# A change to a kernel

A Trainium2 kernel in raw Bass. Each change is traced through the code before it is run; then its result is given, and at the end why.

## The inputs

From the reference program:

~~~python
D_MODEL = 1024
BATCH = 1
SEQ = 512
DEPTH = 1
DEC_BATCH = 8
DEC_SEQ = 4
PAST_LEN = 2048
PAGE_SIZE = 128
SSD_HEADS = 8
SSD_HEAD_DIM = 64
SSD_INNER = SSD_HEADS * SSD_HEAD_DIM
SSD_GROUPS = 2
SSD_STATE = 128
SSD_CONV = 4
SSD_CHUNK = 128
CONV_DIM = SSD_INNER + 2 * SSD_GROUPS * SSD_STATE
ATT_HEADS = 8
ATT_HEAD_DIM = 64
ATT_INNER = ATT_HEADS * ATT_HEAD_DIM
IDX_HEADS = 8
IDX_DIM = 64
TOPK_MAX = 256
Q_BLOCK = 128
N_BUCKETS = 32
MAX_DISTANCE = 128
MEM_TOKENS = 256
MEM_HEADS = 4
MEM_HEAD_DIM = 128
MEM_INNER = MEM_HEADS * MEM_HEAD_DIM
PEER_HEADS = 8
PEER_KEYS = 128
PEER_EXPERTS = PEER_KEYS * PEER_KEYS
PEER_HALF = 128
PEER_QDIM = 2 * PEER_HALF
PEER_TOPK = 16
PEER_BLOCK = 128
MIX_WIDTH = SSD_INNER + ATT_INNER
IN_SPLITS = (SSD_INNER, CONV_DIM, SSD_HEADS, ATT_INNER, ATT_INNER, ATT_INNER, IDX_HEADS * IDX_DIM, IDX_DIM, IDX_HEADS)
IN_COLS = sum(IN_SPLITS)
ALPHA = (2.0 * DEPTH) ** 0.25
BETA = (8.0 * DEPTH) ** -0.25
LN_EPS = 1e-5
~~~

The reference program's inputs, by name, type and shape:

~~~text
x_prompt: float32 [1, 512, 1024]
mem_prompt: float32 [1, 256, 1024]
x_sample: float32 [8, 4, 1024]
cache_k: float32 [161, 128, 8, 64]
cache_v: float32 [161, 128, 8, 64]
cache_kidx: float32 [161, 128, 64]
cache_mem_k: float32 [8, 256, 4, 128]
cache_mem_v: float32 [8, 256, 4, 128]
state_ssm: float32 [8, 8, 64, 128]
state_conv: float32 [8, 3, 1024]
page_table: int32 [8, 16]
w_in: float32 [1024, 3664]
conv_w: float32 [4, 1024]
conv_b: float32 [1024]
dt_bias: float32 [8]
a_log: float32 [8]
d_skip: float32 [8]
ssd_norm_w: float32 [512]
rel_bias: float32 [32, 8]
w_out: float32 [1024, 1024]
ln1_g: float32 [1024]
ln1_b: float32 [1024]
w_cq: float32 [1024, 512]
w_ck: float32 [1024, 512]
w_cv: float32 [1024, 512]
w_co: float32 [512, 1024]
ln2_g: float32 [1024]
ln2_b: float32 [1024]
peer_wq: float32 [1024, 2048]
peer_subkeys: float32 [8, 2, 128, 128]
peer_u: float32 [16384, 1024]
peer_v: float32 [16384, 1024]
ln3_g: float32 [1024]
ln3_b: float32 [1024]
~~~

## The kernel

This version passes the check below. Parts that the changes do not touch are left out, as marked.

~~~python
import itertools
from contextlib import ExitStack
import numpy as np
import concourse.bass as bass
from concourse import mybir
F32 = mybir.dt.float32
F32R = mybir.dt.float32r
I32 = mybir.dt.int32
U32 = mybir.dt.uint32
ALU = mybir.AluOpType
ACT = mybir.ActivationFunctionType
AX_X = mybir.AxisListType.X
P = 128
D = 1024
# ... lines 15 to 20 left out
STILE = NTILE - 1
# ... lines 22 to 29 left out
PH, NKEYS, TOPK = 8, 128, 16
# ... lines 31 to 63 left out
class Ctx:
# ... lines 65 to 71 left out
    def keep(self, stack, name, shape, side="left"):
        return stack.enter_context(self.nc.sbuf_tensor(name, shape, F32, side=side))
# ... lines 74 to 98 left out
def pick_rounds(c, link, sc, t, first, end):
    V, nk, last = c.nc.vector, (t + 1) * P, min(256, SEQ // 4) // 8
    for i in range(first, end):
# ... lines 102 to 105 left out
def load_kidx(c, eng, first, end, arrived):
    for n in range(first, min(end, NB * NPAGE)):
# ... lines 108 to 112 left out
def stage_front(c):
# ... lines 114 to 116 left out
    with ExitStack() as es:
        def sb(name, shape, dt=F32):
            return es.enter_context(nc.sbuf_tensor(name, shape, dt))
# ... lines 120 to 191 left out
        def slot(name):
# ... lines 193 to 195 left out
        with nc.Block() as block:
# ... lines 197 to 251 left out
            def _(pe):
                def take(name):
                    if at[name] >= 2:
                        pe.wait_ge(f["emptied"], at[name] - 1)
                    return slot(name)
# ... lines 257 to 343 left out
                def outputs(t):
# ... lines 345 to 359 left out
                    elif t:
# ... lines 361 to 469 left out
            def _(act):
# ... lines 471 to 476 left out
                def conv_input(j):
                    src = slot(("x", j, 0))
                    empty(("x", j, 0), [(convin_p[:, j, 3:3 + HALF], src[:, 0:HALF])])
                    src, n = slot(("x", j, 1)), SEQ - HALF
# ... lines 481 to 490 left out
                def gate(t):
# ... lines 492 to 495 left out
                    nc.scalar.activation(z[0:n, t], slot(("z", t))[0:n], ACT.Silu).then_inc(f["emptied"], 1)
                def value(t):
                    empty(("v", t), [(c.v[0:rows(t), t], slot(("v", t))[0:rows(t)])])
                def halves(kind, j, dst):
                    for q in range(2):
                        empty((kind, j, q), [(dst[:, q * HALF:(q + 1) * HALF], slot((kind, j, q))[:, 0:HALF])])
                def memory(j):
# ... lines 503 to 506 left out
                    empty(("mem", j), [(c.mkT[:, j] if j < MH else mvT[:, j % 2], slot(("mem", j))[:, 0:MEM])])
                def memory_rows(j):
                    dst = (mko if j < MH else c.mv)[:, :, (j % MH) * P:(j % MH + 1) * P]
                    empty(("memrow", j), [(dst, slot(("memrow", j))[:, 0:MEM].rearrange("p (m n) -> p m n", m=2))])
                def conv_rows(i):
                    empty(("crow", i), [(crow[:, i * 512:(i + 1) * 512], slot(("crow", i))[0:NROWS])])
                def key_rows(j):
# ... lines 514 to 516 left out
                    empty(("krow", j), [(krow[0:n, j % 3], slot(("krow", j))[0:n])])
# ... lines 518 to 543 left out
                src = slot(("small",))
# ... lines 545 to 556 left out
                empty(("bias",), [(bias_row[:], slot(("bias",))[0:H, 0:3 * P])])
# ... lines 558 to 807 left out
def stage_attention(c):
# ... lines 809 to 812 left out
    NKC = PAST // 512
# ... lines 814 to 820 left out
    with ExitStack() as es:
        def sb(name, shape, dt=F32):
            return es.enter_context(nc.sbuf_tensor(name, shape, dt))
# ... lines 824 to 830 left out
        LS = sb("logitsS", [P, 2, NKEY])
# ... lines 832 to 868 left out
        def slot(n):
# ... lines 870 to 872 left out
        def unit(kind, i, b):
            return (kind * 2 * NST + i) * HB + b
        def used(i):
            return (z["log_mm"], i + 1 + i // NST) if i < 2 * NST else (v_used, i - 2 * NST + 1)
        def load_units(eng, parity, first, end):
            for n in range(first + parity, end, 2):
# ... lines 879 to 883 left out
                elif n >= 4:
                    eng.wait_ge(z["idx_mm"], 2 * (NKC + 1))
                for j in range(UP):
                    at = (g * HB + b) * NPAGE + q * UP + j
                    page = eng.value_load(pt[0:1, at:at + 1], min_val=0, max_val=src.shape[0] - 1)
                    eng.dma_start(slot(n)[:, j * 512:(j + 1) * 512],
# ... lines 890 to 892 left out
        with nc.Block() as block:
# ... lines 894 to 905 left out
            def _(pe):
# ... lines 907 to 985 left out
                def k_step(i):
# ... lines 987 to 998 left out
                    for b in range(HB):
                        pe.wait_ge(*arrived(unit(0, i, b)))
                    for k in range(4):
                        for b in range(HB):
                            kk = slot(unit(0, i, b)).rearrange("p (j k n) -> p k j n", j=UP, k=4)
# ... lines 1004 to 1022 left out
                def sample_masks(g):
# ... lines 1024 to 1029 left out
                    for q in range(NKC + 1):
                        n, part = g * (NKC + 1) + q, min(q, NKC - 1)
# ... lines 1032 to 1034 left out
                        nc.tensor.matmul(bank[((7, 3), (6, 5))[g][q % 2]][:, 0:w], exp_rows[part * NS:(part + 1) * NS, g],
                                         mskS[part * NS:(part + 1) * NS, at:at + w], start=True,
# ... lines 1037 to 1049 left out
                def v_step(i):
# ... lines 1051 to 1053 left out
                    for b in range(HB):
                        pe.wait_ge(*arrived(unit(1, i, b)))
                    for j in range(UP):
                        for b in range(HB):
                            ins = nc.tensor.matmul(bank[7 - g][b * HT:(b + 1) * HT, :],
                                                   PTS[:, q * UP + j, b * HT:(b + 1) * HT],
                                                   slot(unit(1, i, b))[:, j * 512:(j + 1) * 512],
# ... lines 1061 to 1200 left out
            def _(dve):
# ... lines 1202 to 1235 left out
                def last_rounds(first, end):
                    pick_rounds(c, link, c.sc_last[:], STILE - 1, first, end)
# ... lines 1238 to 1274 left out
                def sample_rounds(first, end):
                    for i in range(first, end):
# ... lines 1277 to 1309 left out
                def mask_logits(g):
                    for q in range(NKC + 1):
# ... lines 1312 to 1314 left out
                        part = LS[:, g, q * 512:q * 512 + w]
                        link(V.tensor_tensor_reduce(out=part, in0=part, in1=bank[((7, 3), (6, 5))[g][q % 2]][:, 0:w], scale=-1.0,
# ... lines 1317 to 1352 left out
def stage_mix_memory(c):
# ... lines 1354 to 1356 left out
    with ExitStack() as es:
        def sb(name, shape, dt=F32):
            return es.enter_context(nc.sbuf_tensor(name, shape, dt))
# ... lines 1360 to 1386 left out
        with nc.Block() as block:
# ... lines 1388 to 1554 left out
            def _(act):
                used = itertools.count(1)
                def sqrt(st, i, pre, done):
                    act.wait_ge(pre, i + 1)
                    nc.scalar.activation(st[0:rows(i), 14:15], st[0:rows(i), 14:15], ACT.Sqrt).then_inc(done, 1)
# ... lines 1560 to 1715 left out
class Router:
# ... lines 1717 to 1725 left out
    def part(self, x, found, head, res, part):
        V, link, b = self.V, self.link, self.c.route
        i16, gi = found
        i = head % BATCH
        if part == 0:
            self.top16(b.v16[:, 0], i16[:, i, 0], x[:, 0:NKEYS])
        elif part == 1:
            self.top16(b.v16[:, 1], i16[:, i, 1], x[:, NKEYS:2 * NKEYS])
            link(V.tensor_tensor(b.cand[:].rearrange("p (a b) -> p a b", a=TOPK),
                                 b.v16[:, 0].unsqueeze(2).to_broadcast([P, TOPK, TOPK]),
                                 b.v16[:, 1].unsqueeze(1).to_broadcast([P, TOPK, TOPK]), ALU.add))
        else:
            self.top16(res[:, 2, head * TOPK:(head + 1) * TOPK], gi[:, i], b.cand[:])
    def head(self, x, found, head, res):
        for part in range(3):
            self.part(x, found, head, res, part)
    def convert(self, found, n):
        V, link, b = self.V, self.link, self.c.route
        i16, gi = found
        link(V.tensor_scalar(b.ab[:, 0:n, 0], gi[:, 0:n], 4, None, ALU.logical_shift_right))
        link(V.tensor_scalar(b.ab[:, 0:n, 1], gi[:, 0:n], TOPK - 1, None, ALU.bitwise_and))
        link(V.tensor_copy(b.abf[:, 0:n], b.ab[:, 0:n]))
        link(V.tensor_copy(b.i16f[:, 0:n], i16[:, 0:n]))
    def pick(self, head, res):
        V, link, b, i = self.V, self.link, self.c.route, head % BATCH
        link(V.tensor_tensor(b.eq[:].rearrange("p q s n -> p (q s) n"),
                             b.abf[:, i].rearrange("p q s -> p (q s)").unsqueeze(2).to_broadcast([P, 2 * TOPK, TOPK]),
                             self.c.iota[:, 0:TOPK].unsqueeze(1).to_broadcast([P, 2 * TOPK, TOPK]), ALU.is_equal))
        link(V.tensor_tensor(b.eq[:], b.eq[:], b.i16f[:, i].unsqueeze(2).to_broadcast([P, 2, TOPK, TOPK]), ALU.mult))
        link(V.reduce_sum(res[:, 0:2, head * TOPK:(head + 1) * TOPK], b.eq[:], AX_X))
    def rows_of(self, res, first, n, out):
        V, link, b, s = self.V, self.link, self.c.route, slice(first, first + n)
        link(V.scalar_tensor_tensor(b.idf[:, 0:n], res[:, 1, s], float(NKEYS), res[:, 0, s], ALU.mult, ALU.add))
        src = b.idf[:, 0:n]
        link(V.tensor_copy(out, src.rearrange("p (g s) -> p g s", s=GS) if n == 64 else src), self.c.ids_ready)
class RouteBuffers:
    def __init__(self, c, stack):
        def sb(name, shape, dt=F32):
            return stack.enter_context(c.nc.sbuf_tensor(name, shape, dt))
        self.v16, self.cand = sb("v16", [P, 2, TOPK]), sb("cand", [P, TOPK * TOPK])
        self.first, self.second, self.sample = ((sb("i16_" + n, [P, k, 2, TOPK], U32), sb("gi_" + n, [P, k, TOPK], U32))
                                                for n, k in (("first", BATCH), ("second", BATCH), ("sample", 2)))
        self.ab, self.abf = sb("ab", [P, BATCH, 2, TOPK], U32), sb("abf", [P, BATCH, 2, TOPK])
        self.i16f, self.eq = sb("i16f", [P, BATCH, 2, TOPK]), sb("eq", [P, 2, TOPK, TOPK])
        self.res = c.vecs[:, 0:3 * PH * TOPK].rearrange("p (q n) -> p q n", q=3)
        self.idf = c.vecs[:, 3 * PH * TOPK:3 * PH * TOPK + 64]
        self.SS = sb("S_sample", [P, 2, 2 * NKEYS])
BATCH = 4
ROUTED = 7
GS = 4
NG = NKEYS // GS
GR = GS + 1
def score_programs(c, room):
    nc, A, bank = c.nc, c.A, c.bank
    NJ = 2 * PH
# ... lines 1781 to 1784 left out
    part = [room[:, end - n:end] for n, end in zip(sizes, ends)]
    wq = part[0].rearrange("p (i k n) -> p i k n", i=RING, k=KD)
    sk = part[1].rearrange("p (j n) -> p j n", j=NJ)
    qp = part[2].rearrange("p (i n) -> p i n", i=2)
    S0 = part[3]
    SS = c.route.SS
# ... lines 1791 to 1825 left out
            pe.wait_ge(wq_in[j % RING], 16 * (j // RING + 1))
            if j >= 2:
                pe.wait_ge(q_ev, j - 1)
            for q in range(2):
                for k in range(KD):
                    ins = nc.tensor.matmul(c.pair(j % 2)[:, q], wq[:, j % RING, k],
                                           c.hT[:, k, q * HALF:(q + 1) * HALF],
                                           start=k == 0, stop=k == KD - 1)
            ins.then_inc(q_mm, 1)
            if j:
                scores(j - 1)
        scores(NJ - 1)
    def act_scores(act):
        def scores(j):
            act.wait_ge(s_mm, j + 1)
            if j == 2 * ROUTED:
                act.wait_ge(h_split, 2 * KD)
            quarter = slice(j // 2 % 4 * NS, (j // 2 % 4 + 1) * NS)
            dst, i = (S0, j) if j < 2 * ROUTED else (c.S0_last, j - 2 * ROUTED)
            nc.scalar.activation(dst[:, i * NKEYS:(i + 1) * NKEYS], bank[4 + j % 2][:, 0:P], ACT.Copy)
            nc.scalar.activation(SS[quarter, j // 8, (j % 2) * NKEYS:(j % 2 + 1) * NKEYS],
                                 bank[6 + j % 2][quarter, 0:P], ACT.Copy).then_inc(s_ev, 1)
            nc.scalar.activation(S[:, :, j * NKEYS:(j + 1) * NKEYS],
                                 bank[4 + j % 2][:, P:STILE * P].rearrange("p (t n) -> p t n", t=STILE - 1),
                                 ACT.Copy).then_inc(s_ev, 1)
        for j in range(NJ):
            act.wait_ge(q_mm, j + 1)
            if j >= 2:
                act.wait_ge(s_mm, j - 1)
            nc.scalar.activation(qp[:, j % 2].rearrange("p (c t) -> p c t", c=2), c.pair(j % 2),
                                 ACT.Copy).then_inc(q_ev, 1)
            if j:
                scores(j - 1)
        for n in range(AHEAD):
            act.wait_ge(c.u_in[n], 16)
            nc.scalar.activation(uH[:, n], u[:, n], ACT.Copy).then_inc(c.u_hi, 1)
        scores(NJ - 1)
    def dve_scores(dve):
        V = nc.vector
        for k in range(KD):
            V.tensor_copy(hH[:, k], c.hT[:, k, P:SEQ]).then_inc(h_split, 1)
            dve.wait_ge(h_split, 2 * k + 1)
            V.tensor_tensor(hL[:, k], c.hT[:, k, P:SEQ], hH[:, k].bitcast(F32), ALU.subtract).then_inc(h_split, 1)
        dve.wait_ge(h_split, 2 * KD)
        b = c.route
        router = Router(c, dve, Link(dve, d_own))
        for h in range(ROUTED):
            dve.wait_ge(s_ev, 4 * (h + 1))
            keys = slice(h * 2 * NKEYS, (h + 1) * 2 * NKEYS)
            router.head(S0[:, keys], b.first, h, c.res0)
            router.head(S[:, 0, keys], b.second, h, b.res)
            if h == BATCH - 1:
                router.convert(b.first, BATCH)
                for i in range(BATCH):
                    router.pick(i, c.res0)
                router.rows_of(c.res0, 0, 64, c.ids[:, 0:NG // 2, 0:GS])
                router.convert(b.second, BATCH)
                for i in range(BATCH):
                    router.pick(i, b.res)
                router.head(SS[:, 0], b.sample, 0, c.resS)
        dve.wait_ge(s_ev, 4 * PH)
    return pool_scores, sp_scores, pe_scores, act_scores, dve_scores
TB = 32
NTB = (SEQ - P) // TB
ND = SEQ - P
GCOL = GS * ND
UNIT = 4
U_STEP = 4
# ... lines 1894 to 1900 stand in the diff
AHEAD = 3
RH = 4
RB = 3
RG = 5
PUNIT = P // UNIT
GATE_LEAD = 2
DOT_LAG = 6
RA = 3
BY_DVE = UNIT // 2
STORES = 4
NDOT = NG * GR
def at(r, step, base):
    return base if r is None else r * step + base
def dot_at(k):
    return (k // GS, k % GS) if k < NG * GS else (k - NG * GS, GS)
def gather_u(c, pool, k):
    g, s = dot_at(k)
    pool.wait_ge(c.ids_ready, 1 + min(k // 64, 2))
    if k >= RG:
        pool.wait_ge(c.dot_done, k - RG + 1)
    c.nc.gpsimd.indirect_dma_start(c.ug[:, k % RG], None, c.A["u_rows"].rearrange("j i d -> (j i) d"),
                                   bass.IndirectOffsetOnAxis(ap=c.ids[:, g, s:s + 1], axis=0)
                                   ).then_inc(c.ug_in[k % RG], 16)
def low_u(c, n):
    for d in (slice(0, KD // 2), slice(KD // 2, KD)):
        ins = c.nc.gpsimd.tensor_tensor(c.uL[:, n % RU, d], c.u[:, n % RAW, d],
                                        c.uH[:, n % RU, d].bitcast(F32), ALU.subtract)
    ins.then_inc(c.u_split, 1)
def stage_activate(c):
    nc, A, bank = c.nc, c.A, c.bank
    S, hH, hL = c.S, c.hH, c.hL
    with ExitStack() as es:
        def sb(name, shape, dt=F32):
            return es.enter_context(nc.sbuf_tensor(name, shape, dt))
        u, uH, uL = c.u, c.uH, c.uL
        u_in, u_hi, u_split = c.u_in, c.u_hi, c.u_split
        a = c.acts
        slot_ij = c.bcol[:].rearrange("p b n -> p (b n)").rearrange("p (u q t) -> p u q t", u=PUNIT, q=2)
        slot_g = [c.tri, c.low]
        b = c.route
        gsum = sb("gsum", [P, PH])
        hot = c.hT[:].rearrange("p k n -> p (k n)")[:, 0:RH * 2 * UNIT * P].rearrange("p (r t n) -> p r t n", r=RH, n=P)
        G = sb("Gtile", [P, 2, NKEYS, TB])
        u_mm, u_act, g_mm, g_ev = (c.sem(n) for n in ("u_mm", "u_act", "g_mm", "g_ev"))
        a_stored, G_stored = c.a_stored, [c.sem(f"G_stored{i}") for i in range(2)]
        d_own, hot_ready, gated, distance = c.sem("act_dve"), c.sem("hot_ready"), c.sem("hot_gated"), c.sem("hot_distance")
        g_pre, g_exp, res_ready, res_mm, slots_ready = (c.sem("r_" + n) for n in (
            "g_pre", "g_exp", "res", "res_mm", "slots"))
        BUNIT = TB // UNIT
        NUNIT = ND // UNIT
        pool_scores, sp_scores, pe_scores, act_scores, dve_scores = score_programs(
            c, G[:].rearrange("p a j t -> p (a j t)"))
# ... lines 1953 to 1959 stand in the diff
            n = LEAD
# ... lines 1961 to 1969 stand in the diff
                            n += 1
# ... lines 1971 to 1991 stand in the diff
                n += 1
                for _ in range(more):
                    dot(k)
                    k += 1
                flush(i)
                if i == 0:
                    gates_out(STILE)
                if i == 1:
                    tile_gates(STILE)
            assert n == NKEYS and k == NDOT
        def unit_of(p, st, i):
            return ((p - 1) * TSTEP + st) * U_STEP + i
        def nothing(*_):
            return None
        with nc.Block() as block:
            @block.sync
            def _(sp):
                sp_scores(sp)
                def columns(n):
# ... lines 2011 to 2017 stand in the diff
                for i in range(2):
                    sp.wait_ge(G_stored[i], 16 * STORES * (NTB // 2))
                for i in range(RA):
                    sp.wait_ge(a_stored[i], 16 * len(range(i, GS, RA)))
                sp.dma_start(c.G_group[0], A["gates"][0]).then_inc(c.G_in[0], 16)
                sp.dma_start(c.a_group[0], A["acts"][0:GS].rearrange("j p t -> p j t")).then_inc(c.G_in[0], 16)
            @block.gpsimd
            def _(pool):
                pool_scores(pool)
                def columns(n):
                    n += AHEAD
                    if n < NKEYS:
                        pool.wait_ge(u_hi, n + 1)
                        low_u(c, n)
# ... lines 2032 to 2038 stand in the diff
                def high_u(n):
                    act.wait_ge(u_in[n % RAW], 16 * (n // RAW) + 16)
                    if n >= RU:
                        act.wait_ge(u_mm, n - RU + 1)
                    nc.scalar.activation(uH[:, n % RU], u[:, n % RAW], ACT.Copy).then_inc(u_hi, 1)
                def columns(n):
                    if n + AHEAD < NKEYS:
                        high_u(n + AHEAD)
                    act.wait_ge(u_mm, n + 1)
                    if n >= RA:
                        act.wait_ge(a_stored[n % RA], 16 * (n // RA))
                    nc.scalar.activation(a[:, n % RA], column[n % 4][:, 0:ND], ACT.Gelu_apprx_tanh).then_inc(u_act, 1)
                    act.wait_ge(u_act, n + 1)
                    act.dma_start(A["acts"][n], a[:, n % RA]).then_inc(a_stored[n % RA], 16)
                def gates_out(p):
                    act.wait_ge(g_pre, p + 1)
# ... lines 2055 to 2060 stand in the diff
                                         bank[5][:, 0:2 * P].rearrange("p (q u t) -> p q u t", q=2, t=UNIT),
                                         ACT.Copy).then_inc(slots_ready, 1)
                def evict(n):
                    act.wait_ge(g_mm, n + 1)
                    blk, j = n // BUNIT, n % BUNIT
                    if j == 0 and blk >= 2:
                        act.wait_ge(G_stored[blk % 2], 16 * STORES * (blk // 2))
                    nc.scalar.activation(G[:, blk % 2, :, j * UNIT:(j + 1) * UNIT],
                                         bank[2 + n % RB].rearrange("p (j t) -> p j t", t=UNIT),
                                         ACT.Copy).then_inc(g_ev, 1)
                def store(blk, i):
                    if i == 0:
                        act.wait_ge(g_ev, (blk + 1) * BUNIT)
                    part = slice(i * (NG // STORES), (i + 1) * (NG // STORES))
                    act.dma_start(A["gates"][part, :, blk * (GS * TB):(blk + 1) * (GS * TB)].rearrange("g p n -> p g n"),
                                  G[:, blk % 2].rearrange("p (g j) t -> p g (j t)", j=GS)[:, part]
                                  ).then_inc(G_stored[blk % 2], 16)
                def gate(p, n):
                    k, h = n % PUNIT, n % RH
                    act.wait_ge(slots_ready, p)
                    if n >= RH:
                        act.wait_ge(g_mm, n - RH + 1)
                    for q in range(BY_DVE, UNIT):
                        ins = nc.scalar.activation(hot[:, h, UNIT + q], c.iota[:], ACT.Abs,
                                                   bias=slot_ij[:, k, 1, q:q + 1], scale=-1.0)
                    ins.then_inc(distance, 1)
                    act.wait_ge(hot_ready, n + 1)
                    for q in range(BY_DVE):
                        nc.scalar.activation(hot[:, h, UNIT + q], hot[:, h, UNIT + q], ACT.Copy,
                                             scale=slot_g[0][:, k * UNIT + q:k * UNIT + q + 1])
                    act.wait_ge(distance, n + 1)
                    for q in range(BY_DVE, UNIT):
                        m = k * UNIT + q
                        ins = nc.scalar.activation(hot[:, h, UNIT + q], hot[:, h, UNIT + q], ACT.Relu,
                                                   bias=slot_g[0][:, m:m + 1], scale=slot_g[1][:, m:m + 1])
                    ins.then_inc(gated, 1)
                def unit(p, st, i):
                    n = unit_of(p, st, i)
                    j = n % PUNIT
                    if n:
                        evict(n - 1)
                    if n >= BUNIT and n % BUNIT < STORES:
                        store(n // BUNIT - 1, n % BUNIT)
                    for k in range(j + GATE_LEAD if j else 0, min(j + GATE_LEAD + 1, PUNIT)):
                        gate(p, n - j + k)
                def flush(i):
                    if i == 0:
# ... lines 2108 to 2114 stand in the diff
                V = nc.vector
                link = Link(dve, d_own)
                router = Router(c, dve, link)
                def dot(k):
                    g, s = dot_at(k)
                    dve.wait_ge(c.ug_in[k % RG], 16 * (k // RG + 1))
                    if k == NG * GS:
                        dve.wait_ge(c.h_rep, 48)
                    if k:
                        dve.wait_ge(c.dot_done, k)
                    V.tensor_tensor_reduce(out=c.ug[:, k % RG], in0=c.ug[:, k % RG], in1=c.h[:, STILE if s == GS else 0],
                                           scale=1.0, scalar=0.0, op0=ALU.mult, op1=ALU.add,
                                           accum_out=c.dot[:, g, s:s + 1]).then_inc(c.dot_done, 1)
                def tile_pre(p):
                    gm = gates_of(p).rearrange("p (h s) -> p h s", s=TOPK)
                    n = gm.shape[1]
                    link(V.reduce_max(gsum[:, 0:n], gm, AX_X))
                    link(V.tensor_tensor(gm, gm, gsum[:, 0:n].unsqueeze(2).to_broadcast([P, n, TOPK]),
                                         ALU.subtract), g_pre)
                def tile_gates(p):
                    gm = gates_of(p).rearrange("p (h s) -> p h s", s=TOPK)
                    n = gm.shape[1]
                    dve.wait_ge(g_exp, p + 1)
                    link(V.reduce_sum(gsum[:, 0:n], gm, AX_X))
                    link(V.reciprocal(gsum[:, 0:n], gsum[:, 0:n]))
                    link(V.tensor_tensor(gm, gm, gsum[:, 0:n].unsqueeze(2).to_broadcast([P, n, TOPK]),
                                         ALU.mult), res_ready)
                def unit(p, st, i):
                    n = unit_of(p, st, i)
                    j = n % PUNIT
                    if j == 0:
                        dve.wait_ge(slots_ready, p)
                    if n >= RH:
                        dve.wait_ge(g_mm, n - RH + 1)
                    made = UNIT + BY_DVE
                    V.tensor_tensor(hot[:, n % RH, 0:made], c.iota[:].unsqueeze(1).to_broadcast([P, made, P]),
                                    slot_ij[:, j].rearrange("p q t -> p (q t)")[:, 0:made].unsqueeze(2)
                                    .to_broadcast([P, made, P]), ALU.is_equal).then_inc(hot_ready, 1)
                def scores_of(t, h):
                    return c.S0_last if t == 0 else S[:, t - 1, h * 2 * NKEYS:(h + 1) * 2 * NKEYS]
                def rest_of_first(i):
                    if i < 3:
                        router.part(scores_of(0, ROUTED), b.first, ROUTED, c.res0, i)
                    elif i == 3:
                        router.convert(b.first, BATCH)
                    elif i < 8:
                        router.pick(i, c.res0)
                    else:
                        router.rows_of(c.res0, 64, 64, c.ids[:, NG // 2:NG, 0:GS])
                def rest_of_second(i):
                    if i < 3:
                        router.part(scores_of(1, ROUTED), b.second, ROUTED, b.res, i)
                    elif i == 3:
                        router.convert(b.second, BATCH)
                    else:
                        router.pick(i, b.res)
                def rest_of_sample(i):
                    if i < 3:
                        router.part(b.SS[:, 1], b.sample, 1, c.resS, i)
                    elif i == 3:
                        router.convert(b.sample, 2)
                    elif i < 6:
# ... lines 2177 to 2206 stand in the diff
                    dot(dots)
                    dots += 1
                def spare_dot():
                    if dots < places - 1:
                        next_dot()
                def dots_late(k):
                    nonlocal places
# ... lines 2214 to 2220 stand in the diff
                dve.wait_ge(res_ready, STILE + 1)
            @block.tensor
            def _(pe):
                pe_scores(pe)
                def columns(n):
                    pe.wait_ge(u_split, n + 1)
                    if n >= 4:
                        pe.wait_ge(u_act, n - 3)
                    parts = [(w, x, d) for d in range(KD) for w, x in ((uH, hH), (uH, hL), (uL, hH))]
                    for m, (w, x, d) in enumerate(parts):
# ... lines 2231 to 2238 stand in the diff
                def unit(p, st, i):
                    n = unit_of(p, st, i)
                    pe.wait_ge(gated, n + 1)
                    if n >= RB:
                        pe.wait_ge(g_ev, n - RB + 1)
                    for q in range(UNIT):
# ... lines 2245 to 2251 stand in the diff
    with ExitStack() as es:
        def sb(name, shape, dt=F32):
            return es.enter_context(nc.sbuf_tensor(name, shape, dt))
        vH, vL = sb("vH", [P, GS, D], F32R), sb("vL", [P, GS, D], F32R)
        v_rest, G_rest, a_rest = sb("v_rest", [P, GS - 2, D]), sb("G_rest", [P, GCOL]), sb("a_rest", [P, GS, ND])
        v = c.v_raw + [v_rest[:, j] for j in range(GS - 2)]
        G, a = [c.G_group[0], G_rest[:]], [c.a_group[0], a_rest[:]]
        wf = sb("wf", [P, 2, ND])
        wH, wL = sb("wH", [P, GS, ND], F32R), sb("wL", [P, GS, ND], F32R)
        vg = sb("v_gather", [P, GR, D])
        idx = sb("idx_now", [P, 2, GR], U32)
        gact, gw, wnow = sb("gather_act", [P, NG, GR]), sb("gather_w", [P, NG, GR]), sb("w_now", [P, 2, GR])
        y0, yS = sb("y_first", [P, D]), sb("y_sample", [P, D])
        resid, out = sb("resid3", [P, D]), sb("yout", [P, NTILE, D])
        st, gb = sb("mv3", [P, 16]), sb("ln3", [P, 2, D])
        fin = {n: c.sem("fin_" + n) for n in ("gb", "tile", "sample", "pre", "sqrt", "out", "store")}
        f_own = c.sem("fin_dve")
        d_own = c.sem("exp_dve")
        v_in, G_in = c.v_in, c.G_in
        vg_in = [c.sem(f"vg_in{s}", True) for s in range(GR)]
        w_done, v_split, w_full, w_hi = c.sem("w_done"), c.sem("v_split"), c.sem("w_full"), c.sem("w_hi")
        v_hi, v_mm = c.sem("v_hi"), c.sem("v_mm")
        idx_now, idx_seen = c.sem("idx_now"), c.sem("idx_seen")
        gelu_done, acc0, accS, w_taken = c.sem("gelu_done"), c.sem("acc_first"), c.sem("acc_sample"), c.sem("w_taken")
        g_own = c.sem("gather_w")
        def loop(eng, body):
            body(None, 0)
            body(None, 1)
            with eng.Fori(0, NG // 2 - 2) as r:
                for p in range(2):
                    body(r, 2 + p)
            body(None, NG - 2)
            body(None, NG - 1)
        with nc.Block() as block:
            @block.sync
            def _(sp):
                for j in range(2, GS):
                    sp.dma_start(v[j], A["v_rows"][j]).then_inc(v_in[j], 16)
                for i in range(RA):
                    sp.wait_ge(c.a_stored[i], 16 * len(range(i, NKEYS, RA)))
                def body(r, b):
                    if r is None and b == 0:
                        return
                    g, p = at(r, 2, b), b % 2
                    sp.wait_ge(w_done, g * GS + GS)
                    sp.dma_start(G[p], A["gates"][g] if r is None else
                                 A["gates"][bass.ds(g, 1)].rearrange("a p n -> p (a n)")).then_inc(G_in[p], 16)
                    src = A["acts"][g * GS:(g + 1) * GS] if r is None else A["acts"][bass.ds(g * GS, GS)]
                    sp.dma_start(a[p], src.rearrange("j p t -> p j t")).then_inc(G_in[p], 16)
                    for j in range(GS):
                        n = g * GS + j
                        sp.wait_ge(v_split, n + 1)
                        src = A["v_rows"][n:n + 1] if r is None else A["v_rows"][bass.ds(n, 1)]
                        sp.dma_start(v[j], src.rearrange("a p n -> p (a n)")).then_inc(v_in[j], 16)
                    if r is None and b == 1:
                        sp.dma_start(gb[:], A["ln3"].to_broadcast([P, 2, D])).then_inc(fin["gb"], 16)
                loop(sp, body)
                for i, t in enumerate(FINAL):
                    sp.wait_ge(fin["out"], i + 1)
                    dst = A["y_p"][t * P:(t + 1) * P] if t < STILE else A["y_s"]
                    sp.dma_start(dst, out[0:rows(t), t]).then_inc(fin["store"], 16)
                sp.wait_ge(fin["store"], 16 * NTILE)
            @block.gpsimd
            def _(pool):
                v_table = A["v_rows"].rearrange("j i d -> (j i) d")
                ids = c.ids[:].rearrange("p g s -> p (g s)")
                def gather(p, s):
                    nc.gpsimd.indirect_dma_start(vg[:, s], None, v_table, bass.IndirectOffsetOnAxis(
# ... lines 2320 to 2344 left out
            def _(act):
                def body(r, b):
                    g = at(r, 2, b)
                    for j in range(GS):
# ... lines 2349 to 2352 left out
                        if r is None and (b, j) == (0, 0):
                            nc.scalar.activation(gact[:], c.dot[:], ACT.Gelu_apprx_tanh).then_inc(gelu_done, 1)
# ... lines 2355 to 2357 left out
                for i, t in enumerate(FINAL):
                    n = rows(t)
                    act.wait_ge(fin["pre"], i + 1)
                    nc.scalar.activation(st[0:n, 14:15], st[0:n, 14:15], ACT.Sqrt).then_inc(fin["sqrt"], 1)
            @block.vector
            def _(dve):
# ... lines 2364 to 2397 left out
                def body(r, b):
                    g, p = at(r, 2, b), b % 2
                    first = r is None and b == 0
                    for j in range(GS):
# ... lines 2402 to 2404 left out
                        elif not first:
                            split(r, b - 1, GS - 1)
                        if first and j == GS - 1:
                            gather_weights()
                        if j == (GS - 1 if first else 0):
# ... lines 2410 to 2412 left out
                        if not first:
                            add(r, b, j)
                    for s in range(0 if first else GS, GR):
# ... lines 2416 to 2420 left out
                for i, t in enumerate(FINAL):
# ... lines 2422 to 2424 left out
                    elif t < STILE:
# ... lines 2426 to 2433 left out
                    layer_norm(c, link, resid, st, n, gb, out[:, t], fin["pre"], fin["sqrt"], i + 1, fin["out"])
# ... lines 2435 to 2469 left out
def build(nc, A, upto=99, dump=None):
    c = Ctx(nc, A)
    with c.stack, ExitStack() as right:
# ... lines 2473 to 2517 left out
        c.res0, c.resS = c.keep(c.stack, "res_first", [P, 3, PH * TOPK]), c.keep(c.stack, "res_sample", [P, 3, 2 * TOPK])
        c.ids, c.dot = c.stack.enter_context(nc.sbuf_tensor("gather_ids", [P, NG, GR], U32)), c.keep(c.stack, "dots", [P, NG, GR])
# ... lines 2520 to 2522 left out
        c.S = c.keep(c.stack, "S", [P, STILE - 1, 2 * PH * NKEYS])
# ... lines 2524 to 2529 left out
        with ExitStack() as routed:
            c.route = RouteBuffers(c, routed)
            c.hH = routed.enter_context(nc.sbuf_tensor("hH", [P, KD, ND], F32R))
            c.hL = routed.enter_context(nc.sbuf_tensor("hL", [P, KD, ND], F32R))
            c.S0_last = c.hT[:].rearrange("p k n -> p (k n)")[:, KD * NT - 2 * NKEYS:KD * NT]
            c.ug = c.keep(routed, "u_gather", [P, RG, D])
            c.ug_in = [c.sem(f"ug_in{i}", True) for i in range(RG)]
            c.u = c.keep(routed, "u_raw", [P, RAW, KD, P])
            c.uH, c.uL = (routed.enter_context(nc.sbuf_tensor(n, [P, RU, KD, P], F32R)) for n in ("uH", "uL"))
# ... lines 2539 to 2595 left out
def layouts(x):
# ... lines 2597 to 2606 left out
    out = {
# ... lines 2608 to 2633 left out
        "wq_blk": chunks(x["peer_wq"]).reshape(P, KD, 2 * PH, P).transpose(2, 0, 1, 3),
        "subkeysT": x["peer_subkeys"].reshape(2 * PH, NKEYS, P).transpose(2, 0, 1),
# ... lines 2636 to 2652 left out
def kernel(**inputs):
# ... lines 2654 to 2662 left out
    A["gates"] = nc.dram_tensor("gate_table", [NG, P, GCOL], F32, kind="Internal").ap()
# ... lines 2664 to 2667 left out
~~~

## The check

Each version is built for the chip and then run in the instruction-level simulator with its race detector on. The run must end, and the outputs must be finite and agree with the reference within bounds. A version can fail by a data race, a semaphore race, a deadlock, NaN or inf, wrong values, a read of memory that it has not written, or a refusal by the build. The simulator fills memory that was never written with NaN and refuses most reads of bytes that still belong to an earlier tile. The race detector takes semaphore waits and drains, with what follows from them, as order. Queue order serves between TensorE's matmuls and transposes, except in the row-tile case below; on another engine it does not order a compute instruction's write after an earlier compute instruction's read, whatever the distance. It also counts as data races, when nothing orders them, two engines on one PSUM bank and 32-partition quadrant, reads included; two matmuls from different row tiles of one tiling mode into one bank and quadrant; and two Pool instructions in which different Q7 cores both read or both write the same 16 partitions, the cores being counted from each operand's start partition. A wait on an engine's compute instruction covers its earlier compute instructions. Most reads of SBUF or PSUM bytes last written under another tensor's name are refused, padding included.

## Change 1, to the kernel above

~~~diff
--- before.py
+++ after.py
@@ -1894,7 +1894,7 @@
 TSTEP = P // (UNIT * U_STEP)
 LEAD = 4
 STEP_COLS = ((2, 1) * 4, (5, 5, 5, 5, 5, 5, 4, 4), (5,) * 8, (4, 3) * 4)
-STEP_DOTS = ((1, 1, 1, 0, 0, 2, 2, 2), (6,) * 7 + (5,), (7, 6, 6, 6) * 2, (6,) * 8)
+STEP_DOTS = ((1, 1, 1, 0, 0, 2, 2, 2), (6,) * 5 + (5, 5, 7), (6,) * 7 + (8,), (6,) * 8)
 TAIL_DOTS = (2, 1, 1, 1, 1, 0)
 RAW = 3
 RU = 4
@@ -1953,7 +1953,7 @@
         column = [bank[i] for i in (0, 1, 6, 7)]
         def gates_of(p):
             return c.res0[:, 2] if p == 0 else b.res[:, 2] if p < STILE else c.resS[:, 2]
-        def steps(columns, dot, tile_pre, gates_out, tile_gates, slots_in, unit, route, flush):
+        def steps(columns, dot, tile_pre, gates_out, tile_gates, slots_out, slots_in, unit, route, flush):
             n = k = 0
             for n in range(LEAD):
                 columns(n)
@@ -1961,9 +1961,11 @@
             for p in range(STILE):
                 for st in range(TSTEP):
                     nc_, nd = STEP_COLS[p][st], STEP_DOTS[p][st]
-                    routed, gates = st == (0 if p else 5), st == (0 if p else 7)
-                    if routed:
-                        tile_pre(p)
+                    next_tile = st == TSTEP - 1 and p + 1 < STILE
+                    if p == 0 and st == 5:
+                        tile_pre(0)
+                    if next_tile:
+                        tile_pre(p + 1)
                     for i in range(max(U_STEP, nc_, nd)):
                         if i < nc_:
                             columns(n)
@@ -1971,21 +1973,22 @@
                         if i < nd:
                             dot(k)
                             k += 1
-                        if routed and i == 0:
-                            gates_out(p)
-                        if gates and i == 1:
-                            tile_gates(p)
-                        if st == 0 and i == 4 and p:
+                        if p == 0 and (st, i) == (5, 0):
+                            gates_out(0)
+                        if p == 0 and (st, i) == (6, 1):
+                            tile_gates(0)
+                        if next_tile and i == 1:
+                            gates_out(p + 1)
+                        if next_tile and i == 2:
+                            tile_gates(p + 1)
+                        if next_tile and i == 3:
+                            slots_out(p + 1)
+                        if p and (st, i) == (0, 0):
                             slots_in(p)
-                        if st and i < U_STEP:
+                        if i < U_STEP:
                             if p:
                                 unit(p, st, i)
                             route(p, st, i)
-                    if st == 0:
-                        for i in range(U_STEP):
-                            route(p, st, i)
-                        for i in range(U_STEP if p else 0):
-                            unit(p, st, i)
             tile_pre(STILE)
             for i, more in enumerate(TAIL_DOTS):
                 columns(n)
@@ -2011,7 +2014,7 @@
                     if n >= RAW:
                         sp.wait_ge(u_split, n - RAW + 1)
                         sp.dma_start(u[:, n % RAW], A["uT"][n]).then_inc(u_in[n % RAW], 16)
-                steps(columns, *[nothing] * 8)
+                steps(columns, *[nothing] * 9)
                 sp.wait_ge(res_ready, STILE)
                 for j in range(2):
                     sp.dma_start(c.v_raw[j], A["v_rows"][j]).then_inc(c.v_in[j], 16)
@@ -2032,7 +2035,7 @@
                 def dot(k):
                     if k + 2 < NDOT:
                         gather_u(c, pool, k + 2)
-                steps(columns, dot, *[nothing] * 7)
+                steps(columns, dot, *[nothing] * 8)
             @block.scalar
             def _(act):
                 act_scores(act)
@@ -2055,6 +2058,9 @@
                     nc.scalar.activation(gates_of(p), gates_of(p), ACT.Exp).then_inc(g_exp, 1)
                 def slots_in(p):
                     act.wait_ge(res_mm, p)
+                    if p > 1:
+                        act.wait_ge(hot_ready, PUNIT * (p - 1))
+                        act.wait_ge(gated, PUNIT * (p - 1))
                     nc.scalar.activation(slot_g[0][:], bank[5][:, 2 * P:3 * P], ACT.Copy)
                     nc.scalar.activation(slot_g[1][:], bank[5][:, 2 * P:3 * P], ACT.Copy, scale=-1.0)
                     nc.scalar.activation(slot_ij.rearrange("p u q t -> p q u t"),
@@ -2108,7 +2114,7 @@
                         evict(NUNIT - 1)
                     if i < STORES:
                         store(NTB - 1, i)
-                steps(columns, nothing, nothing, gates_out, nothing, slots_in, unit, nothing, flush)
+                steps(columns, nothing, nothing, gates_out, nothing, nothing, slots_in, unit, nothing, flush)
             @block.vector
             def _(dve):
                 dve_scores(dve)
@@ -2177,30 +2183,34 @@
                         router.pick(i - 4, c.resS)
                     elif i == 6:
                         router.rows_of(c.resS, 0, 2 * TOPK, c.ids[:, :, GS])
+                def rest_of_tile(p, k):
+                    if k < 12:
+                        h, part = k // 3, k % 3
+                    elif k == 12 or k == 29:
+                        spare_dot()
+                        router.convert(b.first, BATCH)
+                        return
+                    else:
+                        h, part = BATCH + (k - 13) // 4, (k - 13) % 4
+                    if k > 29:
+                        router.pick(BATCH + k - 30, b.res)
+                    elif part == 3:
+                        router.pick(h - BATCH, b.res)
+                    else:
+                        router.part(scores_of(p + 1, h), b.first, h, b.res, part)
                 def route(p, st, i):
                     if p == 0:
                         slot = st * U_STEP + i
-                        for k in range(slot * 17 // 32, (slot + 1) * 17 // 32):
+                        for k in range(min(17, slot * 17 // 26), min(17, (slot + 1) * 17 // 26)):
                             rest_of_first(k) if k < 9 else rest_of_second(k - 9)
                     elif p == STILE - 1:
                         rest_of_sample(st * U_STEP + i)
                     else:
-                        if st == 0 and i == 2:
-                            dve.wait_ge(res_mm, p)
-                        if i < 3:
-                            router.part(scores_of(p + 1, st), b.first, st, b.res, i)
-                        elif st % BATCH == BATCH - 1:
-                            spare_dot()
-                            router.convert(b.first, BATCH)
-                            if st == PH - 1:
-                                for h in range(BATCH, PH):
-                                    spare_dot()
-                                    router.pick(h, b.res)
-                                spare_dot()
-                        elif st >= BATCH:
-                            router.pick(st - BATCH, b.res)
-                        if st == PH - 1 and i == 2:
-                            router.pick(BATCH - 1, b.res)
+                        slot = st * U_STEP + i
+                        for k in range(min(34, slot * 34 // 28), min(34, (slot + 1) * 34 // 28)):
+                            if k == 2:
+                                dve.wait_ge(res_mm, p)
+                            rest_of_tile(p, k)
                 places = dots = 0
                 def next_dot():
                     nonlocal dots
@@ -2214,7 +2224,7 @@
                     places = k + 1
                     while dots + DOT_LAG <= k:
                         next_dot()
-                steps(nothing, dots_late, tile_pre, nothing, tile_gates, nothing, unit, route, nothing)
+                steps(nothing, dots_late, tile_pre, nothing, tile_gates, nothing, nothing, unit, route, nothing)
                 while dots < NDOT:
                     next_dot()
                 dve.wait_ge(c.dot_done, NDOT)
@@ -2231,8 +2241,10 @@
                         ins = nc.tensor.matmul(column[n % 4][:, 0:ND], w[:, n % RU, d], x[:, d], start=m == 0,
                                                stop=m == len(parts) - 1)
                     ins.then_inc(u_mm, 1)
-                def slots_in(p):
+                def slots_out(p):
                     pe.wait_ge(res_ready, p + 1)
+                    if p > 1:
+                        pe.wait_ge(slots_ready, p - 1)
                     for q in range(3):
                         ins = nc.tensor.transpose(bank[5][:, q * P:(q + 1) * P], b.res[:, q], c.ident[:])
                     ins.then_inc(res_mm, 1)
@@ -2245,7 +2257,7 @@
                         ins = nc.tensor.matmul(bank[2 + n % RB].rearrange("p (j t) -> p t j", t=UNIT)[:, q],
                                                hot[:, n % RH, q], hot[:, n % RH, UNIT + q], start=True, stop=True)
                     ins.then_inc(g_mm, 1)
-                steps(columns, nothing, nothing, nothing, nothing, slots_in, unit, nothing, nothing)
+                steps(columns, nothing, nothing, nothing, nothing, slots_out, nothing, unit, nothing, nothing)
 FINAL = (0, 1, STILE, 2, 3)
 def stage_experts(c):
     nc, A, bank = c.nc, c.A, c.bank
~~~

### Trace

1. Hunks in order.
 - STEP_DOTS: rows p=1 and p=2 are redistributed.
 - `steps`: new callback `slots_out`. `tile_pre`, `gates_out`, `tile_gates` of tile p+1 move to st 7 of tile p. `slots_in` moves to (0,0). Units and routes of st 0 move into the i loop.
 - Sync and gpsimd: nine and eight `nothing` entries.
 - Scalar `slots_in`: waits on `hot_ready`, `gated`; writes slot_g and slot_ij, reads bank 5.
 - Scalar call, then vector `rest_of_tile` and `route`: touch b.first, b.res, res_mm, spare dots.
 - Vector call.
 - Tensor `slots_out`: `slots_ready` wait, transposes into bank 5, res_mm. Tensor call.

2. Counts. Dots by tile: 9; 30+5+5+7=47; 42+8=50; 48; tail 6; total 160 = NG*GR = 32*5. Columns: 4+12+38+40+28+6=128. Both asserts hold. The callbacks after `columns` now number nine. Sync passes nine, gpsimd `dot` plus eight, and the scalar list puts `slots_in` seventh, matching the signature. The vector and tensor lists also match, with tensor's `slots_out` in sixth place.

3. Is routing complete before `tile_pre(p+1)` at st 7? For p=0, slot 25 ends at 26*17//26=17, so all 17 tasks are done by (6,1). For p=1 and 2, slot 27 ends at 28*34//28=34, at (6,3). Tasks 0-11 are heads 0-3, 12 converts, 13-28 are heads 4-7 with picks 0-3, 29 converts, and 30-33 pick heads 4-7. `pick` reads only abf and i16f, which the next convert rewrites after pick 3. Complete.

4. Is b.res overwritten while PE still reads it? The first write is head 0 part 2, k=2, at slot 2, and it is preceded by `dve.wait_ge(res_mm, p)`, raised after the transposes of tile p. Closed by that wait.

5. Bank 5 and the slot tables. `slots_out(p)` for p>1 waits `slots_ready` p-1, raised by the last of the three reads of bank 5. For p=1, res_ready 2 comes from DVE after its `s_ev` wait for all scores, which covers ACT's score reads of that bank. `slots_in(2)` waits hot_ready 32 and gated 32, all 32 units of tile 1. DVE's slot_ij reads and ACT's own slot reads are therefore finished. Neither is exposed.

6. Entry into tile 1. DVE at (1,0,0), unit 0, waits slots_ready 1, from ACT `slots_in(1)` at (1,0,0). That needs res_mm 1 from PE at (0,7,3), which needs res_ready 2 from DVE at (0,7,2). DVE's `tile_gates(1)` there needs g_exp 2 from ACT at (0,7,1). With p=0 no units stand between, and ACT gets there after its columns. ACT at unit 0 then makes gates 0, 1, 2 and needs hot_ready 3, i.e. DVE unit 2 at (1,0,2). DVE reaches it with no g_mm wait. This handshake completes.

7. A middle step of tile 1. ACT in unit j calls gate for `k in range(j + GATE_LEAD if j else 0, min(j + GATE_LEAD + 1, PUNIT))`, so unit j waits `hot_ready` j+3. At j=12, (3,0), it waits 15, from DVE unit 14 at (3,2). DVE unit 14 waits g_mm 11, PE unit 10, whose gate ACT made in unit 8. Nothing in steps 0-6 makes DVE wait for ACT beyond that: `route` waits only on res_mm, already raised. Progress holds.

8. The last step of tile 1, where the new handshake meets this lead. Question: can ACT reach `gates_out(2)` while DVE stands in `tile_gates(2)`? ACT at (1,7,0): columns, then `unit(1, 7, 0)`. n=28, j=28, range(30,31), so `gate(p, 30)`. Inside it: `act.wait_ge(hot_ready, n + 1)`, that is hot_ready 31. `hot_ready` rises once per DVE unit, so 31 requires DVE unit 30, at (1,7,2).

9. DVE in st 7: tile_pre(2), unit 28 at i=0 (hot_ready 29), unit 29 at i=1 (hot_ready 30). At i=2 the shared loop runs `if next_tile and i == 2: tile_gates(p + 1)` before `if i < U_STEP: ... unit(p, st, i)`. `tile_gates(2)` executes `dve.wait_ge(g_exp, p + 1)`, i.e. g_exp 3.

10. Who raises g_exp to 3? Only `gates_out`: tile 0 at (0,5,0) gives 1, tile 1 at (0,7,1) gives 2, tile 2 at (1,7,1) gives 3. On ACT, (1,7,1) follows `unit(1, 7, 0)`, which is stopped at hot_ready 31. DVE holds at 30 until g_exp is 3, and ACT holds g_exp at 2 until hot_ready is 31. Each engine's stream is in order, and the Trainium skill describes both queues as strict FIFO. No other line increments either semaphore, so the cycle holds on every schedule. In the earlier version tile_gates(p) ran in step 0, before any units of that tile, and this cycle did not exist.

11. Remaining places. SP waits res_ready 4, now from `tile_gates(3)` at (2,7,2); S is read for the last time in routing before that, while the placement of `v_raw` is in lines left out. Sample ids come at rest_of_sample(6) in tile 3, before gather 128 at place 126. Neither place would fail earlier.

12. The data orders examined close by waits. The scalar/vector cycle at step 7 of tile 1 is certain and comes first: the run should stop with ACT waiting on `hot_ready` and DVE on `g_exp`. The forecast is a deadlock.

Verdict before the run: it deadlocks (chance of passing: 3 in 100).

### Result

The version deadlocked.

~~~text
DeadlockException: Deadlock detected!
simulate(): machine quiescent with 12 timeline(s) still parked — deadlock:
  Core 0: ACT waits for DVE, DVE waits for ACT.
  The program has branches, so an instruction said to be still to come may never run.
  Core 0: ACT is stuck at I-13418 (Activation, kernel.py:2095): hot_ready (Sem147) is 30 and must be >= 31. DVE I-16151 (TensorTensor, kernel.py:2156) would add 1, but comes 4 instructions after I-16144, where DVE is stuck; 65 more instructions would add to it.
  Core 0: DVE is stuck at I-16144 (TensorReduce, kernel.py:2144): r_g_exp (Sem151) is 2 and must be >= 3. ACT I-13432 (Activation, kernel.py:2058) would add 1, but comes 10 instructions after I-13418, where ACT is stuck; 2 more instructions would add to it.
  Core 0: PE is stuck at I-18983 (EventSemaphore, just before kernel.py:2257): hot_gated 
~~~

## Trying a fix

Steps 8 to 10 found this fault: ACT is stuck at `hot_ready` 30 of 31, DVE at `r_g_exp` 2 of 3, PE behind them (its line is cut). A repair must raise `g_exp` before ACT's unit 28; `gates_out` at i == 0 does.

~~~diff
--- before.py
+++ after.py
@@ -1978,5 +1978,5 @@
                         if p == 0 and (st, i) == (6, 1):
                             tile_gates(0)
-                        if next_tile and i == 1:
+                        if next_tile and i == 0:
                             gates_out(p + 1)
                         if next_tile and i == 2:
~~~

ACT enters (7,0) after unit 27, which asks only for `hot_ready` 30, from DVE unit 29 at i=1. `gates_out` then needs `g_pre`, given at the start of the step, so DVE's `tile_gates` at i=2 passes and its unit 30 frees ACT's unit 28. Tile 2 repeats this with the same offsets. The pool's gathers lag DVE's dots without closing a cycle. A race in the respread routing or in left-out lines, hidden until now, remains the risk. Chance of passing: 85 in 100.

The patched version passed the check.

The pass confirms that the cycle is gone and that the later tiles hold, though not on a chip. The patch cures the fault and keeps the change; ACT now meets `g_pre` one place sooner after `tile_pre`. The "must" of the try is too strict: with `tile_gates` at i == 3 instead, DVE's unit 30 would raise `hot_ready` to 31 first, so ACT could pass unit 28 and reach `gates_out` at i == 1; that version was not run. Another phrase is false: "The pool's gathers lag DVE's dots". `dot` waits on `c.ug_in`, so each gather lands before its dot; of the dots, the pool waits only on those of earlier buffer uses, through `c.dot_done`.

## Why change 1 failed

Each engine follows the order of `steps`, so a lookahead of `GATE_LEAD` units on ACT must not need a DVE unit that stands behind a wait on a later ACT callback. Before the change, `tile_gates(p)` of these tiles ran in step 0 and that step's units followed its i loop, so no unit stood inside the handshake. A chip would hang too: the Trainium skill's TensorE page calls both queues strict FIFO. Not run on a chip.

The trace in hindsight. Steps 8, 9 and 10 decided it, and the message confirms them.

Step 3, "`pick` reads only abf and i16f", is false: it also reads `c.iota` and `b.eq`. Neither is changed by the interleaved tasks in a way that matters, since `pick` rewrites `b.eq` first.

Step 7, "`route` waits only on res_mm", is false: `rest_of_tile` calls `spare_dot()` at k 12 and 29, and `dot` waits on `c.ug_in` and `c.dot_done`. Neither is raised by ACT, though the gathers behind `c.ug_in` follow the `u_hi` waits of the gpsimd engine, and ACT raises `u_hi`. The failing run itself got through steps 0-6 of tile 1, so "Progress holds" stands.

Step 11 rested partly on left-out lines for `v_raw`. The pass of the patched version settles the doubts over bank 5, `b.res`, the slot tables and that placement for the checker. No second fault showed.

To carry over. When a cross-engine handshake is moved into a loop where one engine works units ahead of the other, compute the lookahead count needed just before the handshake and check that the other engine reaches it before its own wait; test a transition with units running, since the first one here had none.
